# A change to a kernel

A Trainium2 kernel in raw Bass. Each change is traced through the code before it is run; then its result is given, and at the end why.

## The inputs

From the reference program:

~~~python
D_MODEL = 1024
BATCH = 1
SEQ = 256
DEPTH = 2
CHUNK = 64
LEFT_CHUNKS = 8
BAND = (LEFT_CHUNKS + 1) * CHUNK
HEAD_DIM = 64
N_HEADS_A = 8
N_HEADS_C = 8
WIDTH_A = N_HEADS_A * HEAD_DIM
WIDTH_C = N_HEADS_C * HEAD_DIM
POOL_WINDOWS = (2, 4, 8, 16)
N_POOL_GROUPS = 4
POOL_GROUP_DIM = 128
WIDTH_B = N_POOL_GROUPS * POOL_GROUP_DIM
REL_CLIP = 128
N_REL = 2 * REL_CLIP + 1
N_BRANCHES = 3
D_FF = 2816
Q_BLOCK = 128
N_MOD = 9
EPS = 1e-6
NEG_INF = -1e30
SPLIT_SIZES = (WIDTH_A, WIDTH_A, WIDTH_A, WIDTH_B, WIDTH_C, WIDTH_C, WIDTH_C, N_HEADS_C, N_BRANCHES * D_MODEL)
D_IN = sum(SPLIT_SIZES)
SPLIT_POINTS = tuple(int(p) for p in np.cumsum(SPLIT_SIZES)[:-1])
HEADS_PER_GROUP = 8
DILATION_GROUPS = ((128, 1), (512, 4), (2048, 16))
N_GROUPS = len(DILATION_GROUPS)
N_ATTN_HEADS = N_GROUPS * HEADS_PER_GROUP
QKV_WIDTH = N_ATTN_HEADS * HEAD_DIM
ATTN_OUT = HEADS_PER_GROUP * HEAD_DIM
CONV_WIDTH = D_MODEL
CONV_K = 3
NUM_BUCKETS = 32
MAX_DISTANCE = 2048
BLOCK = 128
def setup_inputs(seed=0):
    out = dict(first_inputs(seed))
    for name, value in second_inputs(seed + 1).items():
        if name != "x":
            out[name + "_2"] = value
    return out
def setup_inputs(seed=0):
    import zlib
    import numpy as np
    out = dict(_drawn_inputs(seed))
    spreads = {}
    factors = {'qk_gain': 7.405, 'pool_scale': 3.37}
    for name, (base, spread) in spreads.items():
        noise = np.random.default_rng([zlib.crc32(name.encode()), seed]).standard_normal(out[name].shape)
        drawn = base * np.exp(spread * noise) if base else spread * noise
        out[name] = __import__('jax').numpy.asarray(drawn.astype(out[name].dtype))
    for name, factor in factors.items():
        out[name] = (out[name] * factor).astype(out[name].dtype)
    return out
~~~

## The kernel

This version passes the check below. Parts that the changes do not touch are left out, as marked.

~~~python
from contextlib import ExitStack
import numpy as np
import concourse.bass as bass
from concourse import mybir
F32 = mybir.dt.float32
F32R = mybir.dt.float32r
ALU = mybir.AluOpType
ACT = mybir.ActivationFunctionType
AX_X = mybir.AxisListType.X
P = 128
D = 1024
S = 256
TT = S // P
DEPTH = 2
D_FF = 2816
HEAD = 64
# ... lines 17 to 66 left out
HEADS = {"a": 16, "b": 8}
TURNS = {"a": 1, "b": 3}
TURN_STEP, VALUE_STEP = {"a": 2, "b": 1}, {"a": 3, "b": 2}
# ... lines 70 to 76 left out
ID, UPTO, ONES, CAUSAL, CONSTS = 0, 128, 256, 384, 640
class Signal:
    def __init__(self, sem, per, start=0):
        self.sem, self.start = sem, start
        self.base = [start + sum(per[k] for k in STAGES[:s]) for s in range(len(STAGES) + 1)]
    def at(self, s, k):
        return self.base[s] + k
def build(nc, t, out):
    ctx = ExitStack()
    with ctx:
        def sb(name, shape, dt=F32):
            return ctx.enter_context(nc.sbuf_tensor(name, shape, dt))
        def ps(name, shape):
            return ctx.enter_context(nc.psum_tensor(name, shape, F32))
        def signal(name, f=0, a=0, b=0, start=0):
            return Signal(ctx.enter_context(nc.semaphore(name)), {"f": f, "a": a, "b": b}, start)
        proj_at = -(-nc.sbuf_base // 32) * 32
        proj = sb("proj", [P, 32, S])
        w_extra = nc.alloc_sbuf_tensor_at("w_extra", [P, 2, 2, 2048], F32R, offset=proj_at)
        x = sb("x", [P, TT, D])
        h = sb("h", [P, 8, 2, S], F32R)
        work = sb("work", [P, TT, D])
# ... lines 99 to 105 stand in the diff
        tok = sb("tok", [P, TT, 1536])
        temp = sb("temp", [P, 1152])
        probs_t = sb("probs_t", [P, 1152])
        bias_at = -(-nc.sbuf_base // 32) * 32
        bias_t = sb("bias_t", [P, 2, 768])
        const = sb("const", [P, CONSTS])
        params = sb("params", [P, PARAMS])
        seed = sb("seed", [P, 512])
        c_act = sb("c_act", [P, 2, 8])
        squares = sb("squares", [P, TT, 2])
        var = sb("var", [P, TT])
        root = sb("root", [P, TT])
        rstd = sb("rstd", [P, TT])
        head_sq = sb("head_sq", [P, TT, 8])
        head_root = sb("head_root", [P, TT, 8])
        head_rstd = sb("head_rstd", [P, TT, 8])
        eps = sb("eps", [P, 2])
        cum_both = nc.alloc_sbuf_tensor_at("cum_both", [P, S], F32R, offset=bias_at + 4 * S)
        f_raw = bias_t[:, 1, 2 * S:2 * S + 64].rearrange("p (k n) -> p k n", k=8)
        f_val = bias_t[0:8, 1, S:2 * S]
        f_abs = bias_t[0:8, 1, 2 * S:3 * S]
        logf = bias_t[:, 0, 2 * S:3 * S].rearrange("p (t n) -> p t n", t=TT)
# ... lines 128 to 135 left out
        y_high, y_low = y[:, :, 0, :], y[:, :, 1, :]
# ... lines 137 to 144 left out
        proj_f, temp_f, tok_f = flat(proj[:, :, :]), temp[:, :], flat(tok[:, :, :])
        bank = [ps(f"bank{i}", [P, 512]) for i in range(4)]
        acc = ps("acc", [P, 2048])
        small, stat = bank[2], bank[3]
        def acc_at(tt, half):
            return acc[:, 1024 * tt + 512 * half:1024 * tt + 512 * half + 512]
        def half_of(a, tt, half):
            return a[:, tt, 512 * half:512 * half + 512]
        def tokens(tt):
            return slice(P * tt, P * tt + P)
        def silu_at(tt, c):
            return temp[:, 512 * tt:512 * tt + c]
        def hidden_at(tt, c):
            return probs_t[:, 512 * tt:512 * tt + c]
        def gate_at(k, tt, half):
            first = 4096 + 2048 * k + 1024 * tt + 512 * half
            return proj_f[:, first:first + 512]
        def score_places(kind, m):
            if kind == "b":
                return acc[:, 1024:1408], acc[:, 0:768]
            first = 512 * (m % 2)
            return acc[:, first:first + P], acc[:, first + P:first + 3 * P]
        def logit_places(kind, m):
# ... lines 168 to 173 stand in the diff
                return bank[1][:, :]
            if STAGES[s] == "a" and p == 5:
                return bank[2][:, :]
            at = 512 * {"a": (0, 0, 1, 2, 3), "b": (0, 1, 2, 0, 1, 2)}[STAGES[s]][p]
            return acc[:, at:at + 512]
        def conv_u():
            return proj_f[:, 0:8 * (S + 2)].rearrange("p (d n) -> p d n", d=8)
        first_unit = [sum(UNITS[k] for k in STAGES[:s]) for s in range(13)]
        halves_of, unit_before, ring = [], [], []
        for s, kind in enumerate(STAGES):
            for k in range(UNITS[kind]):
                if k == 0 or (kind, k) == ("f", 1):
                    halves_of.append((w_extra[:, k, 0, :], w_extra[:, k, 1, :]))
                    unit_before.append(None)
                else:
                    slot = len(ring) % SLOTS
                    halves_of.append((w_both[:, slot, 0, :], w_both[:, slot, 1, :]))
                    unit_before.append(ring[-SLOTS] if len(ring) >= SLOTS else None)
                    ring.append(len(halves_of) - 1)
        raw_landed = [signal(f"raw_landed{i}") for i in range(RAW)]
        high_ready = signal("high_ready")
# ... lines 195 to 230 left out
        f_split = signal("f_split", 0, 2, 0)
        f_done = signal("f_done", 0, 1, 0)
        f_ready = signal("f_ready", 0, 1, 0)
        f_abs_ready = signal("f_abs_ready", 0, 1, 0)
        logf_turned = signal("logf_turned", 0, 1, 0)
        logf_ready = signal("logf_ready", 0, 1, 0)
        cum_high = signal("cum_high", 0, 1, 0)
        pick_ready = signal("pick_ready")
        step_act = signal("step_act", 0, 2, 0)
        cum_done = signal("cum_done", 0, 2, 0)
        cum_ready = signal("cum_ready", 0, 3, 0)
        copied_c = signal("copied_c", 0, 0, 4)
        conv_in = signal("conv_in", 0, 0, 4)
        conv_ready = signal("conv_ready", 0, 0, 4)
        conv_times = signal("conv_times", 0, 0, 4)
        conv_high = signal("conv_high", 0, 0, 4)
        conv_split = signal("conv_split", 0, 0, 4)
        heads = {"a": 16, "b": 8}
        scores_done = signal("scores_done", 0, 32, 16)
        logits_ready = signal("logits_ready", 0, 32, 16)
        exp_ready = signal("exp_ready", 0, 32, 16)
# ... lines 252 to 260 stand in the diff
        table_stored = signal("table_stored")
        rows_landed = signal("rows_landed")
        const_landed = signal("const_landed")
        x_landed = signal("x_landed")
        table_landed = signal("table_landed")
        first_landed = [signal(f"first_landed{i}") for i in range(4)]
        zeros_ready = signal("zeros_ready")
        params_turned = signal("params_turned")
        params_ready = signal("params_ready")
        c_ready = signal("c_ready")
        c_spread = signal("c_spread")
        first_part = signal("first_part")
        first_done = signal("first_done")
        table_ready = signal("table_ready")
        tables_stored = signal("tables_stored")
        result_ready = signal("result_ready")
        result_stored = signal("result_stored")
        ada_cols = [t["w_ada_all"].rearrange("l (k p) n -> l p k n", p=P)[i] for i in range(4)]
        cols4 = lambda a: a.rearrange("(e k p) n -> e p k n", p=P, k=4)
        cols8 = lambda a: a.rearrange("(k p) n -> p k n", p=P)
        rows2 = lambda a: a.rearrange("(c k p) n -> c p k n", p=P, k=2)
        table_store = nc.dram_tensor("table_store", (40, P, TAB), F32, kind="Internal").ap()
        table_rows = bass.AP(tensor=table_store.tensor, offset=P - 1,
                             ap=[[P * TAB, 40], [TAB - 1, P], [1, S]])
        table_groups = [bass.AP(tensor=table_store.tensor, offset=P - 1 + (20 * half + 8) * P * TAB,
# ... lines 286 to 336 left out
        for s, kind in enumerate(STAGES):
# ... lines 338 to 402 left out
        def _(act):
            activate = nc.scalar.activation
            def high(s, k):
# ... lines 406 to 410 left out
                src, landed, count = raw_of("unit", s, k, 0)
                act.wait_ge(landed, count)
                if unit_before[n] is not None:
# ... lines 414 to 421 left out
                activate(halves_of[n][0], src, ACT.Copy).then_inc(high_ready.sem, 1)
            def wait_used(s, k):
                act.wait_ge(used.sem, used.at(s, k + 1))
            def modulate(s, k):
                p = ADA_AT[STAGES[s]].get(k)
                if p is None or p >= len(ada_pairs(s)) or ada_pairs(s)[p][0] == "scale":
# ... lines 428 to 430 left out
                activate(dst[:, 512 * (p % 2):512 * (p % 2) + 512], ada_bank(s, p), ACT.Copy
                         ).then_inc(mod_ready.sem, 1)
            def square(s, tt, half):
# ... lines 434 to 437 left out
                activate(half_of(work, tt, half), half_of(x, tt, half), ACT.Square,
                         accum_out=squares[:, tt, half:half + 1]).then_inc(squares_ready.sem, 1)
            def norm(s, tt):
# ... lines 441 to 444 left out
                activate(root[:, tt:tt + 1], squares[:, tt, 1:2], ACT.Sqrt, scale=1.0 / D,
                         bias=var[:, tt:tt + 1]).then_inc(root_ready.sem, 1)
            def high_of_h(s, tt, half, merged=0):
                act.wait_ge(h_turned.sem, h_turned.at(s, merged + 2 * tt + half + 1))
                activate(h_high[:, 4 * half:4 * half + 4, tokens(tt)], fours(bank[tt + 2 * half][:, :]), ACT.Copy
# ... lines 450 to 455 left out
            def root_table():
                act.wait_ge(zeros_ready.sem, 2)
                activate(eps[:, 1:2], eps[:, 0:1], ACT.Sqrt)
# ... lines 459 to 475 left out
            def ffn(s):
                def silu(n, tt):
# ... lines 478 to 483 left out
                    activate(silu_at(tt, BLOCKS[n]), bank[tt][:, 0:BLOCKS[n]], ACT.Silu).then_inc(silu_ready.sem, 1)
                def high_of_hidden(n, tt):
# ... lines 486 to 490 left out
                    activate(y_high[:, first:first + c // P, tokens(tt)], fours(bank[2 + tt][:, 0:c]), ACT.Copy
# ... lines 492 to 505 left out
                                high_of_hidden(0, 1)
                            else:
                                high_of_hidden(n - 1, 0)
                                high_of_hidden(n - 1, 1)
                        if k == UP[n] - 1:
                            silu(n, 0)
                            silu(n, 1)
                        high(s, k + 4)
                    for k in range(UP[n], DOWN[n - 1] + (PARTS[n - 1] if n < LAST else 0)):
                        high(s, k + 4)
                        modulate(s, k)
                high_of_hidden(LAST, 0)
                high_of_hidden(LAST, 1)
                early(s)
            def evacuate(s, j, tt, table, dst, func=ACT.Copy):
                activate(dst, bank[(BANK_A if STAGES[s] == "a" else BANK_B)[j] + tt][:, :], func
                         ).then_inc(taken.sem, 1)
            def attention(s, copy_gate, gates_from):
                kind, l = STAGES[s], (s // 3) % 2
                wide, turns, count = {"a": P, "b": 3 * P}[kind], TURNS[kind], HEADS[kind]
                def bias_load(i):
                    src = table_groups[i // 4][i % 4] if kind == "b" else table_rows[l * 20 + i]
# ... lines 528 to 552 stand in the diff
                            c = 2 * (i % 2) + half
                            act.wait_ge(logits_ready.sem, logits_ready.at(s, 2 * i + half + 1))
                            activate(logits, logits, ACT.Exp, bias=neg_top[:, c:c + 1], accum_out=total[:, c:c + 1]
# ... lines 556 to 563 stand in the diff
                        if i % 4 == 0:
                            copy_gate(i // 4 - 1, 1)
                        high(s, gates_from + i // 2 - 1 + 4)
            def sigmoid(s, k):
                g = proj_f[:, 4096 + 2048 * k:6144 + 2048 * k]
                act.wait_ge(taken.sem, taken.at(s + 1, 0))
                activate(g, g, ACT.Sigmoid).then_inc(gates_ready.sem, 1)
            def end_of_mixer(s, first_out):
                for half in range(2):
                    high_of_h(s, 0, half, 4)
                high(s, first_out + 2)
                high(s, first_out + 3)
                for half in range(2):
                    high_of_h(s, 1, half, 4)
                early(s)
            def mixer_a(s):
                l = (s // 3) % 2
                u = lambda tt: tok[:, tt, 512:1024]
                def squares_of_heads(i, tt):
                    j = QK_A[i]
                    if tt == 0:
                        act.wait_ge(part_done.sem, part_done.at(s, PART_A.index(j) + 1))
# ... lines 586 to 589 left out
                    activate(temp[:, 512 * tt:512 * tt + 512], bank[BANK_A[j] + tt][:, :], ACT.Square
                             ).then_inc(head_squared.sem, 1)
                def roots_of_heads(i, tt):
                    act.wait_ge(head_summed.sem, head_summed.at(s, 2 * i + tt + 1))
                    activate(head_root[:, tt, :], head_sq[:, tt, :], ACT.Sqrt, scale=1.0 / HEAD, bias=eps[:, 0:1]
                             ).then_inc(head_rooted.sem, 1)
                def heads_out(i, tt):
# ... lines 597 to 599 left out
                    activate(proj[:, 4 * i:4 * i + 4, tokens(tt)], fours(bank[BANK_A[j] + tt][:, :]), ACT.Copy,
# ... lines 601 to 624 left out
                for k in range(4, G_A):
# ... lines 626 to 629 left out
                    if k == 6:
                        for g in range(4):
                            act.wait_ge(pool_y_done.sem, pool_y_done.at(s, 1))
                            activate(y_high[:, g, :], acc[:, 512 * g + S:512 * g + 2 * S], ACT.Copy,
# ... lines 634 to 645 left out
                    if k == 11:
                        act.wait_ge(side_landed.sem, side_landed.at(s, 48))
                        activate(f_high, f_raw, ACT.Copy).then_inc(f_split.sem, 1)
                    if k in (17, 19):
                        j = k // 2
                        for tt in range(TT):
                            block_ready(j, tt)
                            evacuate(s, j, tt, None, tok[:, tt, 1024 * (j - 8):1024 * (j - 8) + 512])
                    high(s, k + 4)
                    modulate(s, k)
                    if k == 14:
                        act.wait_ge(f_abs_ready.sem, f_abs_ready.at(s, 1))
                        activate(f_abs, f_abs, ACT.Exp, scale=-1.0).then_inc(step_act.sem, 1)
                        act.wait_ge(step_act.sem, step_act.at(s, 1))
                        activate(f_abs, f_abs, ACT.Ln, bias=1.0).then_inc(step_act.sem, 1)
                    if k == 18:
                        act.wait_ge(cum_done.sem, cum_done.at(s, 2))
                        activate(cum_both[0:104, :], acc[0:104, 0:S], ACT.Copy, scale=-1.0).then_inc(cum_high.sem, 1)
# ... lines 664 to 672 left out
            def mixer_b(s):
# ... lines 674 to 678 left out
                def copy_block(j, tt):
                    block_ready(j, tt)
                    evacuate(s, j, tt, None, tok[:, tt, 512 * (j - 2):512 * (j - 2) + 512])
# ... lines 682 to 695 left out
                for k in range(4, G_B):
# ... lines 697 to 699 left out
                    if 10 <= k < 18 and k % 2 == 0:
# ... lines 701 to 704 left out
                        activate(temp[:, 0:512], bank[(k - 10) % 4][:, :], ACT.Copy).then_inc(copied_c.sem, 1)
                    if 18 <= k < 22:
                        i = k - 18
                        act.wait_ge(conv_times.sem, conv_times.at(s, i + 1))
                        activate(y_high[:, 2 * i:2 * i + 2, :], pairs(temp[:, 512:1024]), ACT.Copy
                                 ).then_inc(conv_high.sem, 1)
                    if 26 <= k:
                        i = k - 26
                        wait_used(s, k)
                        activate(flat(proj[:, 2 * i:2 * i + 2, :]), bank[i % 4][:, :], ACT.Copy,
                                 scale=HEAD ** -0.5 if i < 6 else 1.0).then_inc(qk_ready.sem, 1)
# ... lines 716 to 740 left out
            activate(flat(c_act[:, :, :]), params[:, CVEC:CVEC + 16], ACT.Silu).then_inc(c_ready.sem, 1)
            for i in range(4):
                g = params[:, QKG + 2 * i:QKG + 2 * i + 1]
                activate(g, g, ACT.Copy, scale=HEAD ** -0.5).then_inc(c_ready.sem, 1)
            for p in range(2):
                act.wait_ge(first_done.sem, p + 1)
                activate(shift_all[:, 512 * p:512 * p + 512], bank[p][:, :], ACT.Copy).then_inc(mod_ready.sem, 1)
# ... lines 748 to 766 left out
        def _(dve):
# ... lines 768 to 774 left out
            def low(s, k):
# ... lines 776 to 781 left out
                tensor(halves_of[n][1], raw_of("unit", s, k, 0)[0], halves_of[n][0].bitcast(F32), ALU.subtract
# ... lines 783 to 790 left out
            def sum_step(s, p, k):
                name, layer, c0 = ada_pairs(s)[p]
                src, landed, count = raw_of("half", s, p, k // 4)
                if k % 4 == 0:
                    dve.wait_ge(landed, count)
# ... lines 796 to 802 left out
            def scale_ready(s, k):
                p = ADA_AT[STAGES[s]].get(k)
                if p is None or p >= len(ada_pairs(s)) or ada_pairs(s)[p][0] != "scale":
# ... lines 806 to 845 left out
            def low_of_h(s, tt, half, merged=0):
                dve.wait_ge(h_high_ready.sem, h_high_ready.at(s, merged + 2 * tt + half + 1))
                dst = slice(4 * half, 4 * half + 4)
                tensor(h_low[:, dst, tokens(tt)], fours(bank[tt + 2 * half][:, :]),
                       h_high[:, dst, tokens(tt)].bitcast(F32), ALU.subtract).then_inc(h_ready.sem, 1)
# ... lines 851 to 878 left out
            def ffn(s):
# ... lines 880 to 888 left out
                def low_of_hidden(n, tt):
# ... lines 890 to 892 left out
                    tensor(y_low[:, dst, tokens(tt)], fours(bank[2 + tt][:, 0:c]),
                           y_high[:, dst, tokens(tt)].bitcast(F32), ALU.subtract).then_inc(hidden_split.sem, 1)
# ... lines 895 to 898 left out
                low(s, 5)
                low_of_hidden(0, 0)
                product(0, 1)
                low(s, 6)
                low(s, 7)
                for n in range(1, LAST + 1):
                    for k in range(GATE[n], DOWN[n - 1] + (PARTS[n - 1] if n < LAST else 0)):
                        if k == GATE[n]:
                            if n > 1:
                                low_of_hidden(n - 1, 0)
                            low_of_hidden(n - 1, 1)
                        if k == DOWN[n - 1] - 1:
                            product(n, 0)
                            product(n, 1)
                        low(s, k + 4)
                        scale_ready(s, k)
                low_of_hidden(LAST, 0)
                low_of_hidden(LAST, 1)
                scale_ready(s, DOWN[LAST])
                early(s)
            def attention(s, gates_from):
# ... lines 920 to 930 stand in the diff
                        dve.wait_ge(turned_done.sem, turned_done.at(s, TURNS[kind] * (m - ago + 1)))
                    if not forget:
                        dve.wait_ge(bias_landed[m % 2].sem, bias_landed[m % 2].at(s, 16 * (m // 2 + 1)))
                    if kind == "a" and not forget:
                        linked(nc.vector.memset(bias_t[0:HEAD, m % 2, 192:256], NEG))
                    for half, (score, logit) in enumerate(zip(score_places(kind, m), logit_places(kind, m))):
                        c = 2 * (m % 2) + half
                        dve.wait_ge(scores_done.sem, scores_done.at(s, 2 * m + half + 1 if kind == "b" else
                                                                    2 * (m - m % 2) + 4))
                        if forget:
                            bias = causal[:, 128:256] if half == 0 else causal[:, 0:256]
                            linked(fused(out=logit, in0=score, scalar=cum_q[:, half, m - 8:m - 7], in1=bias,
                                         op0=ALU.add, op1=ALU.add))
                        else:
                            bias = grouped(bias_t[:, m % 2, 0:groups * S])
                            if half == 0:
                                bias = bias[:, :, 128:256]
                            linked(tensor(grouped(logit), grouped(score), bias, ALU.add))
                        nc.vector.tensor_reduce(neg_top[:, c:c + 1], logit, AX_X, ALU.max, negate=True
                                                ).then_inc(logits_ready.sem, 1)
                def normalize(m):
                    for half, logit in enumerate(logit_places(kind, m)):
                        c = 2 * (m % 2) + half
                        dve.wait_ge(exp_ready.sem, exp_ready.at(s, 2 * m + half + 1))
# ... lines 955 to 969 stand in the diff
                        sum_step(s, 5, i - SUM_HEAD)
                    if kind == "b" and i < count:
                        normalize(i)
            def merge(s, tt, half, group, last_unit, gates, first=False, last=False):
                acc_wait(s, 3 * group, last_unit, tt, half)
                w, g = half_of(work, tt, half), gate_at(gates, tt, half)
                if first:
                    tensor(w, acc_at(tt, half), g, ALU.mult).then_inc(acc_taken.sem, 1)
                    return
                part = temp[:, 512 * half:512 * half + 512]
                tensor(part, acc_at(tt, half), g, ALU.mult).then_inc(acc_taken.sem, 1)
                taken_before = 4 * group + 2 * tt + half
                dve.wait_ge(acc_taken.sem, acc_taken.at(s, taken_before + 1))
                add = tensor(w, w, part, ALU.add)
                if last:
                    add.then_inc(normed.sem, 1)
            def mixer_a(s):
                l = (s // 3) % 2
                def heads_in(i):
                    j = QK_A[i]
                    for tt in range(TT):
                        dve.wait_ge(head_squared.sem, head_squared.at(s, 2 * i + tt + 1))
                        nc.vector.tensor_reduce(head_sq[:, tt, :],
                                                temp[:, 512 * tt:512 * tt + 512].rearrange("p (h e) -> p h e", e=HEAD),
                                                AX_X, ALU.add).then_inc(head_summed.sem, 1)
                    for tt in range(TT):
                        dve.wait_ge(head_rooted.sem, head_rooted.at(s, 2 * i + tt + 1))
                        linked(nc.vector.reciprocal(head_rstd[:, tt, :], head_root[:, tt, :]))
                        tensor(hidden_at(tt, 512).rearrange("p (h e) -> p h e", e=HEAD),
                               bank[BANK_A[j] + tt][:, :].rearrange("p (h e) -> p h e", e=HEAD),
                               head_rstd[:, tt, :].unsqueeze(2).to_broadcast([P, 8, HEAD]), ALU.mult
# ... lines 1001 to 1005 left out
                for k in range(4, G_A):
# ... lines 1007 to 1011 left out
                    if k == 6:
                        for g in range(4):
                            dve.wait_ge(pool_high.sem, pool_high.at(s, g + 1))
                            fused(out=y_low[:, g, :], in0=acc[:, 512 * g + S:512 * g + 2 * S],
                                  scalar=params[:, POOLS + 4 * l + g:POOLS + 4 * l + g + 1],
                                  in1=y_high[:, g, :].bitcast(F32), op0=ALU.mult, op1=ALU.subtract
# ... lines 1018 to 1024 left out
                    if k == 15:
                        dve.wait_ge(step_act.sem, step_act.at(s, 2))
                        fused(out=f_val, in0=f_val, scalar=0.0, in1=f_abs, op0=ALU.min, op1=ALU.subtract
# ... lines 1028 to 1034 left out
                    if k == 19:
# ... lines 1036 to 1038 left out
                        for r in (32, 96):
                            fused(out=cum_both[r:r + 8, :], in0=acc[r:r + 8, 0:S], scalar=-1.0,
                                  in1=cum_both[r:r + 8, :].bitcast(F32), op0=ALU.mult, op1=ALU.subtract
# ... lines 1042 to 1050 left out
                    if k == 12:
                        dve.wait_ge(f_split.sem, f_split.at(s, 1))
                        tensor(f_low, f_raw, f_high.bitcast(F32), ALU.subtract).then_inc(f_split.sem, 1)
# ... lines 1054 to 1079 left out
            def mixer_b(s):
                l = (s // 3) % 2
                def conv(i):
# ... lines 1083 to 1103 left out
                    tensor(y_low[:, 2 * i:2 * i + 2, :], pairs(temp[:, 512:1024]),
                           y_high[:, 2 * i:2 * i + 2, :].bitcast(F32), ALU.subtract).then_inc(conv_split.sem, 1)
# ... lines 1106 to 1156 left out
            nc.vector.tensor_copy(probs_t[:, 0:1024].rearrange("p (k n) -> p k n", k=8),
# ... lines 1158 to 1180 left out
        def _(pe):
            mm = nc.tensor.matmul
            def triple(dst, a_h, a_l, b_h, b_l, start):
                mm(dst, a_h, b_h, start=start, stop=False, skip_group_check=True)
                mm(dst, a_h, b_l, start=False, stop=False, skip_group_check=True)
                return mm(dst, a_l, b_h, start=False, stop=True, skip_group_check=True)
# ... lines 1187 to 1213 left out
            def row_unit(s, k, tt, src, tiles, start=False, last=False, taken_before=None, halves=(0, 1)):
                wh, wl = weights(s, k, 2)
                for half in halves:
                    if taken_before is not None:
# ... lines 1218 to 1236 left out
            def ada(s, k):
                p = ADA_AT[STAGES[s]].get(k)
                if p is None or p >= len(ada_pairs(s)):
# ... lines 1240 to 1245 left out
                mm(ada_bank(s, p), ones, ada_sum[:, :], start=True, stop=True, skip_group_check=True
# ... lines 1247 to 1314 left out
            def attention(s, gate_unit):
                kind = STAGES[s]
                groups, turns, count, ago = {"a": 1, "b": GROUPS2}[kind], TURNS[kind], HEADS[kind], VALUE_STEP[kind]
                wide = P * groups
                def score(m, half):
                    forget = m >= 8
                    h_no = m % 8
                    rows_ = slice(HEAD * (h_no % 2), HEAD * (h_no % 2) + HEAD)
                    dst = score_places(kind, m)[half]
                    w = P * (1 + half)
                    for g in range(groups):
                        qt, kt = (4 * g, 12 + 4 * g) if kind == "b" else ((8, 12) if forget else (0, 4))
                        last = mm(dst[:, w * g:w * g + w], proj[rows_, qt + h_no // 2, P * half:P * half + P],
                                  proj[rows_, kt + h_no // 2, 0:w], start=True, stop=not forget,
                                  skip_group_check=True)
                    return last
                def forget_score(m, half):
                    at = slice(HEAD * (m % 2), HEAD * (m % 2) + 40)
                    w = P * (1 + half)
                    return mm(score_places(kind, m)[half][:, 0:w], pick[at, m - 8:m - 7].to_broadcast([40, P]),
                              cum_both[at, 0:w], start=False, stop=True, skip_group_check=True)
# ... lines 1336 to 1343 left out
                        return
                    if m:
                        pe.wait_ge(logits_ready.sem, logits_ready.at(s, 2 * m))
                    for half in range(2):
                        last = [score(m, half), score(m + 1, half)]
                        if m >= 8:
                            last = [forget_score(m, half), forget_score(m + 1, half)]
                        last[0].then_inc(scores_done.sem, 1)
                        last[1].then_inc(scores_done.sem, 1)
                def turn(m):
                    o = 576 * (m % 2) if kind == "a" else 0
                    for part in range(turns):
                        n = turns * m + part
                        if part < 2:
                            pe.wait_ge(probs_ready.sem, probs_ready.at(s, 2 * m + (part + 1 if kind == "b" else 2)))
                        if n >= 2:
                            pe.wait_ge(turned_ready.sem, turned_ready.at(s, n - 1))
                        for j, g3 in enumerate((part,) if kind == "b" else (0, 1, 2)):
                            for g in range(groups):
                                c = o + (P * g if g3 == 0 else wide + S * g + P * (g3 - 1))
                                d = wide * j + P * g
# ... lines 1365 to 1396 stand in the diff
                for tt in range(TT):
                    for i in range(4):
                        if tt == 0 and i == 3:
                            for half in range(2):
                                turn_h(s, 1, half, 4)
                        if i % 2 == 0:
                            pe.wait_ge(h_ready.sem, h_ready.at(s, 4 + 2 * tt + i // 2 + 1))
                        for half in range(2):
                            row_unit(s, first + i, tt, h, (2 * i, 2 * i + 1), start=i == 0, last=i == 3,
                                     taken_before=(8 if STAGES[s] == "a" else 4) if i == 0 else None, halves=(half,))
                            if (tt, i, half) == (1, 3, 0):
                                turn_next(s)
            def mixer_a(s):
                def block(j, part, tt, fresh=False, first_row=0, end=None):
                    if part == 0 and j in (6, 7, 8, 9):
                        pe.wait_ge(qk_ready.sem, qk_ready.at(s, 2 * (j - 6) + tt + 1))
                    elif part == 0 and j >= 2:
                        before = {2: 0, 3: 1, 4: 2}.get(j, j - 1)
                        pe.wait_ge(taken.sem, taken.at(s, TAKEN_A.index((before, tt)) + 1))
                    block_unit(s, 2 * j + part, tt, bank[BANK_A[j] + tt][:, :], part, 2, fresh, first_row, end)
                def turn_heads(i):
# ... lines 1418 to 1436 left out
                for k in range(4, G_A):
# ... lines 1438 to 1446 left out
                    if k == 5:
# ... lines 1448 to 1450 left out
                        for g in range(4):
                            mm(acc[:, 512 * g:512 * g + S], tok[:, 0, 512 + P * g:512 + P * g + P],
                               proj_f[:, 384 * g:384 * g + S], start=True, stop=False, skip_group_check=True)
                            last = mm(acc[:, 512 * g + P:512 * g + S], tok[:, 1, 512 + P * g:512 + P * g + P],
                                      proj_f[:, 384 * g + S:384 * g + S + P], start=False, stop=True,
                                      skip_group_check=True)
                        last.then_inc(pool_d_done.sem, 1)
                    if k == 6:
                        for g in range(4):
                            pe.wait_ge(pool_d_ready.sem, pool_d_ready.at(s, g + 1))
                            last = mm(acc[:, 512 * g + S:512 * g + 2 * S], proj_f[:, 1536 + P * g:1536 + P * g + P],
                                      proj[:, 8 + g, :], start=True, stop=True, skip_group_check=True)
# ... lines 1463 to 1476 left out
                        pe.wait_ge(f_ready.sem, f_ready.at(s, 1))
                        for tt in range(TT):
                            last = nc.tensor.transpose(acc[:, S + 8 * tt:S + 8 * tt + 8], f_val[:, tokens(tt)],
                                                       ident[0:8, 0:8])
                        last.then_inc(logf_turned.sem, 1)
                    if k == 18:
                        pe.wait_ge(logf_ready.sem, logf_ready.at(s, 1))
                        mm(acc[:, S + 32:S + 40], upto[:, 0:P], logf[:, 0, 0:8], start=True, stop=True,
                           skip_group_check=True)
                        mm(acc[:, S + 40:S + 48], upto[:, P:S], logf[:, 0, 0:8], start=True, stop=False,
                           skip_group_check=True)
                        mm(acc[:, S + 40:S + 48], upto[:, 0:P], logf[:, 1, 0:8], start=False, stop=True,
                           skip_group_check=True).then_inc(cum_done.sem, 1)
                        mm(acc[0:104, 0:S], logf[:, 0, 0:104], upto, start=True, stop=False, skip_group_check=True)
                        mm(acc[0:104, P:S], logf[:, 1, 0:104], upto[:, 0:P], start=False, stop=True,
                           skip_group_check=True).then_inc(cum_done.sem, 1)
                    ada(s, k)
                pe.wait_ge(taken.sem, taken.at(s, TAKEN_A.index((8, 1)) + 1))
                pe.wait_ge(cum_ready.sem, cum_ready.at(s, 3))
                pe.wait_ge(pick_ready.sem, 1)
                pe.wait_ge(qk_ready.sem, qk_ready.at(s, 8))
# ... lines 1498 to 1504 stand in the diff
                        row_unit(s, WA + i, tt, y, (2 * i, 2 * i + 1), start=i == 0, last=i == 1)
                ada(s, 29)
                for tt in range(TT):
                    for i in range(2):
                        row_unit(s, WC + i, tt, y, (4 + 2 * i, 5 + 2 * i), start=i == 0, last=i == 1,
                                 taken_before=4 if i == 0 else None)
                mod_wait(s, 6)
                last_rows(s, WO_A)
            def mixer_b(s):
                def block(j, part, tt, fresh=False, first_row=0, end=None):
                    if part == 0 and j in (2, 3, 4, 6):
                        before = {2: 0, 3: 1, 4: 2, 6: 5}[j]
                        pe.wait_ge(taken.sem, taken.at(s, TAKEN_B.index((before, tt)) + 1))
                    first = 2 * j if j < 5 else G_B + 2 * (j - 5)
                    block_unit(s, first + part, tt, bank[BANK_B[j] + tt][:, :], part, 2, fresh, first_row, end)
                block(0, 0, 0, True)
                block(0, 1, 0, True)
                block(1, 0, 0)
                block(1, 1, 0, False, 0, 2)
                turn_h(s, 1, 0)
                turn_h(s, 1, 1)
# ... lines 1526 to 1536 left out
                        pe.wait_ge(conv_split.sem, conv_split.at(s, i + 1))
                        if i == 0:
                            mod_wait(s, 3)
                        for tt in range(TT):
                            row_unit(s, k, tt, y, (2 * i, 2 * i + 1), start=i == 0, last=i == 3)
                    else:
                        j = k - 10 if k < WCONV else k - 14
                        if j < 4:
                            before = TAKEN_B.index((4 if j < 2 else 3, j % 2))
                            pe.wait_ge(taken.sem, taken.at(s, before + 1))
                        elif j < 12 and j % 2 == 0:
                            pe.wait_ge(copied_c.sem, copied_c.at(s, (j - 4) // 2 + 1))
                        elif j < 12:
                            pe.wait_ge(conv_in.sem, conv_in.at(s, (j - 4) // 2 + 1))
                        elif j < 16:
                            pe.wait_ge(conv_times.sem, conv_times.at(s, j - 11))
                        else:
                            pe.wait_ge(qk_ready.sem, qk_ready.at(s, j - 15))
                        channel_unit(s, k, bank[j % 4])
                    if k == 28:
                        pe.wait_ge(acc_taken.sem, acc_taken.at(s, 4))
                    ada(s, k)
# ... lines 1559 to 1565 stand in the diff
                last_rows(s, WO_B)
            pe.wait_ge(const_landed.sem, 16)
            pe.wait_ge(rows_landed.sem, 48)
            nc.tensor.transpose(acc[:, 0:PARAMS], tok_f[0:PARAMS, 2048:2048 + P], ident[0:PARAMS, 0:PARAMS]
                                ).then_inc(params_turned.sem, 1)
            pe.wait_ge(table_landed.sem, 80)
            mm(acc[0:24, 512:512 + TAB], tok_f[0:32, TAB:TAB + 24], tok_f[0:32, 2 * TAB:3 * TAB], start=True, stop=True
               ).then_inc(params_turned.sem, 1)
            pe.wait_ge(c_spread.sem, 1)
            for p in range(4):
                w = place8(first_places[p])
                if p % 2 == 0:
                    pe.wait_ge(first_part.sem, 8 * (p // 2 + 1))
                    mm(bank[p][:, :], ones, w[:, 0, :], start=True, stop=False, skip_group_check=True)
                else:
                    pe.wait_ge(first_landed[p].sem, 16)
                    for k in range(8):
                        mm(bank[p][:, :], probs_t[:, P * k:P * k + P], w[:, k, :], start=k == 0, stop=False,
                           skip_group_check=True)
                mm(bank[p][:, :], ones[0:1, :], first_bias[p // 2][:, 512 * (p % 2):512 * (p % 2) + 512], start=False, stop=True,
                   skip_group_check=True).then_inc(first_done.sem, 1)
# ... lines 1587 to 1611 left out
        for half in range(2):
# ... lines 1613 to 1615 left out
def kernel(**inputs):
# ... lines 1617 to 1621 left out
    qk_gains = np.repeat(a["qk_gain"].reshape(8, 1, HEAD), 2, axis=1)
# ... lines 1623 to 1645 left out
~~~

## The check

Each version is built for the chip and then run in the instruction-level simulator with its race detector on. The run must end, and the outputs must be finite and agree with the reference within bounds. A version can fail by a data race, a semaphore race, a deadlock, NaN or inf, wrong values, a read of memory that it has not written, or a refusal by the build. The simulator fills memory that was never written with NaN and refuses most reads of bytes that still belong to an earlier tile.

## Change 1, to the kernel above

~~~diff
--- before.py
+++ after.py
@@ -99,7 +99,9 @@
         raw = sb("raw", [P, RAW, 2048])
         w_both = sb("w_both", [P, SLOTS, 2, 2048], F32R)
         ada_sum = sb("ada_sum", [P, 512])
+        y_at = -(-nc.sbuf_base // 32) * 32
         y = sb("y", [P, 8, 2, S], F32R)
+        probs_odd = nc.alloc_sbuf_tensor_at("probs_odd", [P, 1152], F32, offset=y_at + 4 * 2 * S * 4)
         scale_all = sb("scale_all", [P, D])
         shift_all = sb("shift_all", [P, D])
         gate_all = sb("gate_all", [P, D])
@@ -168,6 +170,10 @@
             wide = {"a": P, "b": 3 * P}[kind]
             first = 576 * (m % 2) if kind == "a" else 0
             return temp[:, first:first + wide], temp[:, first + wide:first + 3 * wide]
+        def turned_place(kind, m):
+            if kind == "a":
+                return probs_t[:, 576 * (m % 2):576 * (m % 2) + 3 * P]
+            return (probs_odd if m % 2 else probs_t)[:, :]
         turned = [acc[:, 1536:1920], stat[:, 0:384]]
         def ada_bank(s, p):
             if STAGES[s] == "f":
@@ -252,9 +258,9 @@
         probs_ready = signal("probs_ready", 0, 32, 16)
         turned_done = signal("turned_done", 0, 16, 24)
         turned_ready = signal("turned_ready", 0, 16, 24)
-        out_done = signal("out_done", 0, 16, 8)
-        y_high_ready = signal("y_high_ready", 0, 16, 8)
-        y_ready = signal("y_ready", 0, 16, 8)
+        out_done = signal("out_done", 0, 8, 4)
+        y_high_ready = signal("y_high_ready", 0, 8, 4)
+        y_ready = signal("y_ready", 0, 8, 4)
         bias_landed = [signal(f"bias_landed{i}", 0, 64, 64) for i in range(2)]
         gates_ready = signal("gates_ready", 0, 2, 1)
         acc_taken = signal("acc_taken", 0, 12, 8)
@@ -528,25 +534,23 @@
                     dst = bias_t[:, i % 2, :]
                     dst = dst.rearrange("p (g n) -> p g n", g=3) if kind == "b" else dst[:, 0:S]
                     act.dma_start(dst, src).then_inc(bias_landed[i % 2].sem, 16)
-                def out_part(m):
-                    act.wait_ge(out_done.sem, out_done.at(s, m + 1))
-                    tile, r0 = m // 2, HEAD * (m % 2)
-                    activate(y_high[r0:r0 + HEAD, tile, :], small[r0:r0 + HEAD, S:2 * S], ACT.Copy
-                             ).then_inc(y_high_ready.sem, 1)
+                def out_pair(tile):
+                    act.wait_ge(out_done.sem, out_done.at(s, tile + 1))
+                    activate(y_high[:, tile, :], small[:, S:2 * S], ACT.Copy).then_inc(y_high_ready.sem, 1)
                 act.wait_ge(table_stored.sem, 160 if kind == "b" else 80 * (l + 1))
                 for i in range(2):
                     bias_load(i)
-                for i in range(count + VALUE_STEP[kind]):
-                    if kind == "b" and i >= VALUE_STEP[kind]:
-                        out_part(i - VALUE_STEP[kind])
+                for i in range(count + TURN_STEP[kind] + 1):
+                    pair_at = i - VALUE_STEP[kind] - 1
+                    if pair_at >= 0 and pair_at % 2 == 0:
+                        out_pair(pair_at // 2)
                     m = i - TURN_STEP[kind]
                     if 0 <= m < count:
-                        o = 576 * (m % 2) if kind == "a" else 0
                         for part in range(turns):
                             n = turns * m + part
                             w = 3 * wide // turns
                             act.wait_ge(turned_done.sem, turned_done.at(s, n + 1))
-                            activate(probs_t[:, o + w * part:o + w * part + w], turned[n % 2][:, 0:w], ACT.Copy
+                            activate(turned_place(kind, m)[:, w * part:w * part + w], turned[n % 2][:, 0:w], ACT.Copy
                                      ).then_inc(turned_ready.sem, 1)
                     if i < count:
                         for half, logits in enumerate(logit_places(kind, i)):
@@ -556,8 +560,6 @@
                                      ).then_inc(exp_ready.sem, 1)
                         if i + 2 < 8:
                             bias_load(i + 2)
-                    if kind == "a" and i >= VALUE_STEP[kind]:
-                        out_part(i - VALUE_STEP[kind])
                     if i % 4 == 3 and i < count:
                         copy_gate(i // 4, 0)
                     if i % 2 == 0 and 0 < i <= count:
@@ -920,11 +922,10 @@
                 kind = STAGES[s]
                 groups, ago, count, values = {"a": 1, "b": GROUPS2}[kind], TURN_STEP[kind], HEADS[kind], VALUE_STEP[kind]
                 grouped = lambda a: a.rearrange("p (g n) -> p g n", g=groups)
-                def out_part(m):
-                    tile, r0 = m // 2, HEAD * (m % 2)
-                    dve.wait_ge(y_high_ready.sem, y_high_ready.at(s, m + 1))
-                    tensor(y_low[r0:r0 + HEAD, tile, :], small[r0:r0 + HEAD, S:2 * S],
-                           y_high[r0:r0 + HEAD, tile, :].bitcast(F32), ALU.subtract).then_inc(y_ready.sem, 1)
+                def out_pair(tile):
+                    dve.wait_ge(y_high_ready.sem, y_high_ready.at(s, tile + 1))
+                    tensor(y_low[:, tile, :], small[:, S:2 * S], y_high[:, tile, :].bitcast(F32), ALU.subtract
+                           ).then_inc(y_ready.sem, 1)
                 def logits(m):
                     forget = m >= 8
                     if m >= ago:
@@ -955,15 +956,17 @@
                         linked(nc.vector.reciprocal(share[:, c:c + 1], total[:, c:c + 1]))
                         nc.vector.tensor_scalar(logit, logit, share[:, c:c + 1], None, ALU.mult
                                                 ).then_inc(probs_ready.sem, 1)
-                for i in range(count + values):
-                    if kind == "b" and i >= values:
-                        out_part(i - values)
+                for i in range(count + ago + 1):
+                    pair_at = i - values - 1
+                    pair = pair_at // 2 if pair_at >= 0 and pair_at % 2 == 0 else None
+                    if kind == "b" and pair is not None:
+                        out_pair(pair)
                     if i < count:
                         logits(i)
                     if kind == "a" and 1 <= i <= count:
                         normalize(i - 1)
-                    if kind == "a" and i >= values:
-                        out_part(i - values)
+                    if kind == "a" and pair is not None:
+                        out_pair(pair)
                     if i % 2 and 3 <= i <= count + 1:
                         low(s, gates_from + (i - 1) // 2 + 3)
                     if kind == "a" and SUM_HEAD <= i < SUM_HEAD + 8:
@@ -1365,32 +1368,33 @@
                                 last = nc.tensor.transpose(turned[n % 2][:, d:d + P], temp[:, c:c + P], ident)
                         last.then_inc(turned_done.sem, 1)
                 def values(m):
-                    o = 576 * (m % 2) if kind == "a" else 0
                     if m:
-                        pe.wait_ge(y_ready.sem, y_ready.at(s, m))
-                    pe.wait_ge(turned_ready.sem, turned_ready.at(s, turns * (m + 1)))
+                        pe.wait_ge(y_ready.sem, y_ready.at(s, m // 2))
+                    pe.wait_ge(turned_ready.sem, turned_ready.at(s, turns * (m + 2)))
                     base = 1024 if m >= 8 else 0
                     for half in range(2):
                         parts = [(0, 0)] if half == 0 else [(0, 1), (1, 2)]
                         todo = [(g, kt, g3) for kt, g3 in parts for g in range(groups)]
                         for j, (g, kt, g3) in enumerate(todo):
-                            c = (512 * g if kind == "b" else base) + P * (m % 8 // 2)
-                            p0 = o + wide * g3 + P * g
-                            last = mm(small[:, S + P * half:S + P * half + P], tok[:, kt, c:c + P],
-                                      probs_t[:, p0:p0 + P], start=j == 0, stop=j == len(todo) - 1,
-                                      skip_group_check=True)
+                            for head in (m, m + 1):
+                                r0 = HEAD * (head % 2)
+                                c = (512 * g if kind == "b" else base) + P * (m % 8 // 2) + r0
+                                p0 = wide * g3 + P * g
+                                last = mm(small[r0:r0 + HEAD, S + P * half:S + P * half + P], tok[:, kt, c:c + HEAD],
+                                          turned_place(kind, head)[:, p0:p0 + P], start=j == 0,
+                                          stop=j == len(todo) - 1, skip_group_check=True)
                     last.then_inc(out_done.sem, 1)
                 for i in range(count + ago):
                     if kind == "a" and 2 <= i < count + 2:
                         turn(i - 2)
                     if i < count:
                         scores(i)
-                    if i >= ago:
-                        values(i - ago)
                     if kind == "b" and 1 <= i <= count:
                         turn(i - 1)
                     if i < count:
                         gate_unit(i // 4, i // 2 % 2, i % 2)
+                    if i >= ago and (i - ago) % 2 == 0:
+                        values(i - ago)
             def last_rows(s, first):
                 for half in range(2):
                     turn_h(s, 0, half, 4)
@@ -1498,7 +1502,7 @@
                 pe.wait_ge(taken.sem, taken.at(s, TAKEN_A.index((9, 1)) + 1))
                 mod_wait(s, 5)
                 attention(s, lambda q, part, tt: block(10 + q, part, tt))
-                pe.wait_ge(y_ready.sem, y_ready.at(s, 16))
+                pe.wait_ge(y_ready.sem, y_ready.at(s, 8))
                 mod_wait(s, 5)
                 for tt in range(TT):
                     for i in range(2):
@@ -1559,7 +1563,7 @@
                 pe.wait_ge(qk_ready.sem, qk_ready.at(s, 12))
                 mod_wait(s, 6)
                 attention(s, lambda q, part, tt: block(5 + q, part, tt))
-                pe.wait_ge(y_ready.sem, y_ready.at(s, 8))
+                pe.wait_ge(y_ready.sem, y_ready.at(s, 4))
                 for tt in range(TT):
                     for i in range(2):
                         row_unit(s, WATTN + i, tt, y, (2 * i, 2 * i + 1), start=i == 0, last=i == 1)
~~~

### Trace

1. The hunks in order.
   - `probs_odd` [P,1152] F32 is placed inside `y` at byte 8192.
   - `turned_place` selects the transposed-probability buffer.
   - `out_done`, `y_high_ready` and `y_ready` go from 16/8 to 8/4 increments per stage.
   - ACT: `out_pair` replaces `out_part`, with new loop bounds, and the copies go to `turned_place`.
   - DVE: `out_pair` and new loop bounds.
   - PE: `values` handles two heads, writing `small` at partitions 0:64 and 64:128, and moves to the end of the trip.
   - The final `y_ready` waits become 8 and 4.

2. Bytes of `probs_odd`. `y` is 8*2*256*4 = 16384 B per partition, at 2048 B per tile. The alias covers 8192 to 12800, which is tiles 4, 5 and part of 6, inside `y`. `y_at` is rounded to 32 in the same way as `proj_at`. Total space does not grow.

3. Does kind "b" use tiles 4 to 6 during attention? Its eight heads give pairs 0..3, so `out_pair` writes tiles 0..3, and the `WATTN` rows read `(2 * i, 2 * i + 1)` for i<2, also 0..3. Kind "a" fills tiles 0..7, but there `turned_place` returns slices of `probs_t` only.

4. Are the convolution's `y` values dead when ACT first writes `probs_odd`? That write is m=1 at ACT i=2, after `turned_done` from `turn(1)`. PE issues that turn after the convolution `row_unit` calls, and the Trainium skill's tensor-engine page says matmuls start and complete in program order. The DVE writes of `y_low` precede those rows through `conv_split`. The later overwrite of these tiles comes in another stage, after PE finished `values(6)`, which `out_done` 4 and `y_ready` 4 report.

5. Kind "b" on PE, `ago` = 2, range(10). `values(0)` runs at i=2, `values(2)` at 4, `values(4)` at 6, `values(6)` at 8, each after `turn(i-1)`. `values(0)` waits for `turned_ready` 3*2 = 6, meaning heads 0 and 1. ACT supplies them at i=1 and i=2, and `turn(1)` is already issued in PE trip 2. `values(6)` waits for 24 and `y_ready` 3.

6. Kind "b" on ACT, range(8+1+1) = 10. `pair_at` = i-3, so pairs 0,1,2,3 come at i=3,5,7,9. DVE has the same trips, since its `ago` is `TURN_STEP` = 1. Could ACT at i=3 block something `values(0)` needs? The turns for heads 0 and 1 were copied by the end of trip 2's copy section; `values(0)` precedes PE's trip 3. DVE at i=3 needs only ACT's trip-3 `out_pair`, and then goes on to `logits(3)`. No cycle.

7. Middle trip. PE i=4: `values(2)` waits for `y_ready` 1 (DVE i=3) and `turned_ready` 12 (ACT i=4, m=3, fed by `turn(3)` just before). Last trip: PE i=8 gets `y_ready` 3 from DVE i=7; ACT and DVE do pair 3 at i=9; PE then waits for `y_ready` 4. The total of 4 matches.

8. Does moving `values` behind `gate_unit` close a loop? At i=4 the gate is block 6, which waits for `taken` of block 5, tt 0. ACT gives that at its i=3 by `copy_gate(0, 0)`, and block 5's tt=0 second part was computed at PE i=2. At i=5 it needs tt 1, copied at ACT i=4. ACT's trip 3 needs only `values(0)`, and trip 4 has no pair. `high` at i=4 is for unit `gates_from` + 5. The slot count and raw-buffer waits are left out, but the gate units no longer stand behind the same trip's `values`.

9. Reuse of the buffers in "b". ACT writes m=2 to `probs_t` at i=3, after `out_pair(0)` at the top of that trip has waited for `out_done` 1. That increment sits on the last matmul of `values(0)`, which read both heads. m=3 to `probs_odd` follows at i=4. m=4 follows `out_pair(1)` at i=5. The new two-head reads are covered.

10. Kind "a", PE `ago` = 3, range(19). `values(0)` at i=3, `values(14)` at i=17. `values(0)` needs `turned_ready` 2, from ACT i=3 copying `turn(1)` of PE i=3. ACT and DVE run range(19) with pairs at i=4,6,...,18, which is 8 pairs.

11. ACT i=4 in "a" waits for `out_done` 1 and then overwrites the even `probs_t` slot with m=2. DVE i=4 does `logits(4)` and `normalize(3)` before `out_pair(0)`. `logits(4)` needs `turned_done` 3 (PE `turn(2)` at i=4) and `scores_done` 12 (PE pair 4,5 at i=4, which waits for `logits_ready` 8, given at DVE i=3). PE trip 4 contains no `values`. PE i=5 `values(2)` needs `turned_ready` 4 (ACT i=5) and `y_ready` 1 (DVE i=4). The end: `values(14)` needs 16 and `y_ready` 7, given by pair 6 at i=16; pair 7 follows at i=18 and the final wait is 8.

12. Shapes. lhsT `tok[:, kt, c:c + HEAD]` is K=128, M=64; the moving operand is [128,128]; output is 64 partitions at 0 or 64. Column offset `r0` picks the same columns that formerly produced rows `r0`. The skill allows output starts of 0/32/64/96. K covers the whole array, so these are column tiles of one row position. The page does not say whether fp32 has a further limit on column tiles. `turned_place` offsets `wide * g3 + P * g` stay under 384 ("a") or 1152 ("b"), and the ACT copies fill all of these first.

13. Interleaved accumulation groups. For j=0, head m starts on quadrants 0-1 and head m+1 on 2-3 of bank 2. Does the second start erase the first's bits? The skill's PSUM page clears per bank and written quadrants, so head m's later accumulations still add. The second half's start clears only bits; the first half's finished data stays.

14. PSUM conflicts on `small`. `values(m)` waits for `y_ready` m//2. DVE's read follows ACT's via `y_high_ready`, so both readers are done before PE writes again. `out_pair` reads 128 partitions, all written by the two heads. DVE has one PSUM input. The bank tables of the gate blocks are not printed. The `ada` product on `bank[2]` in "a" is at unit 29, after the final `y_ready` wait.

15. Remaining counts: `Signal.base` sums 8 and 4, equal to the increments, so later stages keep their thresholds. In "b" the last DVE pair at i=9 has no logits or normalize after it.

16. No fault stands. The riskiest new access is ACT's write of `probs_odd` over live `y` bytes and its reuse per pair. It is closed by `act.wait_ge(out_done.sem, out_done.at(s, tile + 1))` ahead of the copies, and by `turned_done` for the first write. The remaining doubt is builder treatment of fp32 column tiles at partition 64. The forecast is that the version passes.

Verdict before the run: it passes the check (chance of passing: 86 in 100).

### Result

The version passed the check. It also gave the right result on a Trainium2 chip.

## Why change 1 passed

A near version read memory that it had not written, or went out of bounds:

~~~text
RuntimeError: Attempt to read data for sbuf tensor scale_all (id: 16) accessed memory that's potentially conflicting with
  - probs_odd_50 (line 104, 
~~~

From that version to this one:

~~~diff
--- before.py
+++ after.py
@@ -102,5 +102,5 @@
         y_at = -(-nc.sbuf_base // 32) * 32
         y = sb("y", [P, 8, 2, S], F32R)
-        probs_odd = nc.alloc_sbuf_tensor_at("probs_odd", [P, 1152], F32, offset=y_at + 8 * 4 * S * 2)
+        probs_odd = nc.alloc_sbuf_tensor_at("probs_odd", [P, 1152], F32, offset=y_at + 4 * 2 * S * 4)
         scale_all = sb("scale_all", [P, D])
         shift_all = sb("shift_all", [P, D])
~~~

The easiest place to break is the placement of `probs_odd`, a buffer laid by hand over memory that another name owns. `y` is 8 * 2 * 256 * 4 = 16384 bytes per partition, 2048 per tile. The passing line, `offset=y_at + 4 * 2 * S * 4`, gives 8192, so the 4608 bytes end at 12800: tiles 4, 5 and the first 512 bytes of 6. In kind "b" the four pairs write tiles 0 to 3 and the attention rows read the same four, so those bytes are free once the convolution rows have been multiplied. The first odd-head copy waits for `turned_done`, which PE raises after those rows.

The near version's `8 * 4 * S * 2` is 16384, exactly the end of `y`. There `probs_odd` covers all 4096 bytes of `scale_all` and 512 bytes of what follows. The message names a read of `scale_all` conflicting with `probs_odd`, and this offset is the only line that differs. The rule comes from the code's sizes and the message: the overlay must end inside bytes that are dead while it is in use.

Reuse is also ordered: `act.wait_ge(out_done.sem, out_done.at(s, tile + 1))` stands before the next copies into either buffer, and `out_done` rises only on the last matmul of `values`, issued after every matmul that reads either head.

The trace in hindsight. The forecast was right. Step 2 decided it, with bytes 8192 to 12800 inside `y`; steps 3 and 4 showed those tiles unused by kind "b" attention.

Step 8 is false in "ACT's trip 3 needs only `values(0)`": the trip also waits for head 2's `turned_done` and for `logits_ready` of head 3. PE's trip 3 feeds both before trip 4, so no cycle follows. Step 16 is false in "over live `y` bytes": step 4 had shown them dead.

Step 14 placed the `bank[2]` product at unit 29 although `ADA_AT` is not printed, and step 8 left slot and raw waits unseen. The result settles the doubt in steps 12 and 16 about fp32 outputs at partition 64: the build accepts them, and the chip run was right.

To carry over. When a change lays a new buffer by a hand-computed offset over an existing one, compute its first and last byte against the host's size, then check that the covered tiles are dead for every stage that uses the overlay.
